# A change to a kernel

A Trainium2 kernel in raw Bass. Each change is traced through the code before it is run; then its result is given, and at the end why.

## The inputs

From the reference program:

~~~python
D_MODEL = 1024
BATCH = 1
SEQ = 2048
DEPTH = 1
MLA_HEADS = 8
MLA_Q_RANK = 256
MLA_KV_RANK = 128
MLA_NOPE_DIM = 64
MLA_ROPE_DIM = 32
MLA_QK_DIM = MLA_NOPE_DIM + MLA_ROPE_DIM
MLA_V_DIM = 64
MLA_WIDTH = MLA_HEADS * MLA_V_DIM
DSA_HEADS = 8
DSA_KV_HEADS = 2
DSA_HEAD_DIM = 64
DSA_WIDTH = DSA_HEADS * DSA_HEAD_DIM
DSA_ROT_DIM = DSA_HEAD_DIM // 4
IDX_HEADS = 8
IDX_DIM = 32
IDX_ROT_DIM = IDX_DIM // 4
INDEX_TOPK_MAX = 256
ROPE_THETA = 500000.0
Q_BLOCK = 128
NORM_EPS = 1e-6
IN_SPLITS = (
    MLA_Q_RANK, MLA_KV_RANK, MLA_ROPE_DIM, MLA_WIDTH,
    DSA_HEADS * DSA_HEAD_DIM, DSA_KV_HEADS * DSA_HEAD_DIM,
    DSA_KV_HEADS * DSA_HEAD_DIM, DSA_WIDTH,
    IDX_HEADS * IDX_DIM, IDX_DIM, IDX_HEADS,
    D_MODEL, D_MODEL,
)
D_IN = sum(IN_SPLITS)
N_MIXERS = 4
EPS = 1e-6
NEG = -1e30
BIG = 1e30
T5_BUCKETS = 32
T5_MAX_DIST = 128
ATTN_HEADS = 16
HEAD_DIM = D_MODEL // ATTN_HEADS
KV_HEADS = 4
GQA = ATTN_HEADS // KV_HEADS
SWA_WINDOW = 128
RWKV_HEAD = 64
def setup_inputs(seed=0):
    out = dict(first_inputs(seed))
    for name, value in second_inputs(seed + 1).items():
        if name != "x":
            out[name + "_2"] = value
    return out
def setup_inputs(seed=0):
    import zlib
    import numpy as np
    out = dict(_drawn_inputs(seed))
    spreads = {}
    factors = {'norm_gain': 8.0,
     'b_merge': 8.0,
     'mla_q_norm': 8.0,
     'mla_kv_norm': 8.0,
     'mla_q_gain': 8.0,
     'mla_k_gain': 8.0,
     'dsa_q_gain': 8.0,
     'dsa_k_gain': 8.0,
     'norm_g_2': 5.798,
     'a_sinks_2': 64.0}
    for name, (base, spread) in spreads.items():
        noise = np.random.default_rng([zlib.crc32(name.encode()), seed]).standard_normal(out[name].shape)
        drawn = base * np.exp(spread * noise) if base else spread * noise
        out[name] = __import__('jax').numpy.asarray(drawn.astype(out[name].dtype))
    for name, factor in factors.items():
        out[name] = (out[name] * factor).astype(out[name].dtype)
    return out
~~~

## The kernel

This version passes the check below. Parts that the changes do not touch are left out, as marked.

~~~python
import math
from contextlib import ExitStack
import numpy as np
import concourse.bass as bass
from concourse import mybir
from concourse.alu_op_type import AluOpType as ALU
F32 = mybir.dt.float32
F32R = mybir.dt.float32r
BF16 = mybir.dt.bfloat16
I32 = mybir.dt.int32
ACT = mybir.ActivationFunctionType
AX = mybir.AxisListType
P = 128
T = 2048
NT = T // P
D = 1024
KD = D // P
GT = 512
# ... lines 19 to 32 left out
WH, WKV, WG = 16, 4, 4
# ... lines 34 to 58 left out
def mm3(pe, out, l, r, start, stop):
    pe.matmul(out, l[0], r[1], start=start, stop=False)
    pe.matmul(out, l[1], r[0], start=False, stop=False)
    return pe.matmul(out, l[0], r[0], start=False, stop=stop)
# ... lines 63 to 91 left out
def stage_front(nc, sem, ident, a, h_dram, qkT, qbT, kbT, qiT, kiT, va, vb, wi, bias, mla):
# ... lines 93 to 96 left out
    S = 4
    stores_of = lambda z: 96 if BLOCKS[z % 6] == 5 else 32
    stored_until = lambda z: sum(stores_of(y) for y in range(z % S, z, S))
    with ExitStack() as c:
# ... lines 101 to 132 left out
        p_p = c.enter_context(nc.psum_tensor("b_p_p", [P, 2, GT], F32))
# ... lines 134 to 144 left out
        const_in, gain_in, pos_in, freq_made, w_hi, w_lo, trig_r, trig, ident_made = (
            sem(f"b_{n}") for n in ("const_in", "gain_in", "pos_in", "freq_made", "w_hi", "w_lo", "trig_r", "trig",
                                    "ident_made"))
# ... lines 148 to 813 left out
def stage_attention(nc, sem, tag, ident, layer, space):
    units = layer.units
    R, S = layer.small, layer.split_ring
# ... lines 817 to 827 left out
    BANKS = 6
    ring = lambda *use: turn_of[use] % BANKS
    n_sub = lambda n, s: 4 * n + s
    with ExitStack() as c:
# ... lines 832 to 834 left out
        shift = sb("shift", [P, R, 4])
        th = sb("th", [P, S, GT], F32R)
        tl = sb("tl", [P, S, GT], F32R)
        sums = sb("sums", [P, R, 2, 4])
# ... lines 839 to 845 left out
        scored, moved, shifted, exped, turned, hi_done, lo_done, multiplied, inverted, inv_turned, spread_done, weighed, out_done = (
# ... lines 847 to 849 left out
        stored, lowered, totaled = layer.stored, sem(f"{tag}_lowered"), sem(f"{tag}_totaled")
        n_s = [sum(-(-k // GT) for u in units[:n] for k in u["keys"]) for n in range(len(units) + 1)]
        output_read = weighed if layer.packed else out_done
        layer.setup(nc, sem, space, dict(exped=exped, inverted=inverted, multiplied=multiplied, moved=moved,
                                            lo_done=lo_done, n_b=n_b, n_s=n_s, scored=scored, turned=turned))
# ... lines 855 to 1066 left out
class Mla(Attention):
    scale = QK ** -0.5
    tag = "mla"
    def __init__(self, nc, qkT, va, oT, bias_job, at, lo_odd):
# ... lines 1071 to 1084 left out
        self.stored = [nc.alloc_semaphore(name=f"mla_stored{p}") for p in range(2)]
# ... lines 1086 to 1098 left out
        for stored, count in self.t_all:
# ... lines 1100 to 1170 left out
        return mm3(self.nc.tensor, out, q, k, start=True, stop=True)
# ... lines 1172 to 1183 left out
WIDE = 2 * GT
# ... lines 1185 to 1195 left out
def index_steps(tiles, chunks):
    order = gate_order()
    total = len(order) * KD
# ... lines 1199 to 1204 left out
    steps, given = [("W", 0), ("W", 1)], 0
# ... lines 1206 to 1221 left out
        before, after = tiles[n - 1] if n else None, tiles[n - 2] if n >= 2 else None
# ... lines 1223 to 1248 left out
class IndexInputs:
    def __init__(self, nc, space, at, qiT, kiT, wi, h_dram, w_in, b_merge):
# ... lines 1251 to 1260 left out
        self.k_in, self.bias_in, self.w_loaded = (nc.alloc_semaphore(name=f"i_{n}")
                                                  for n in ("k_in", "bias_in", "w_loaded"))
        self.q_in, self.h_in = ([nc.alloc_semaphore(name=f"i_{n}{x}") for x in range(count)]
                                for n, count in (("q_in", 2), ("h_in", NG)))
        self.g_stored = [nc.alloc_semaphore(name=f"i_g_stored{x}") for x in range(2)]
        self.m_stored, self.m_last = (nc.alloc_semaphore(name=f"i_m_{n}") for n in ("stored", "last"))
        self.w_hi, self.w_split = (nc.alloc_semaphore(name=f"i_{n}") for n in ("w_hi", "w_split"))
# ... lines 1268 to 1283 left out
    def load_h(self, sp, half, t0, t1):
        s = slice(t0, t1)
        sp.dma_start(self.hT[half][:, s].rearrange("p t k n -> p t (k n)").bitcast(F32), self.h_dram[half, :, s])\
            .then_inc(self.h_in[t0 // 4], 16)
# ... lines 1288 to 1306 left out
def stage_index(nc, sem, ident, given, space, mask, gates, after):
    with ExitStack() as c:
        sb = lambda n, s, d=F32: space(f"i_{n}", s, d)
        hT, q, k, w, bias_m, ws = given.hT, given.q, given.k, given.w, given.bias_m, given.ws
        k_in, q_in, h_in, bias_in, w_loaded = given.k_in, given.q_in, given.h_in, given.bias_in, given.w_loaded
# ... lines 1312 to 1336 left out
        p_s = c.enter_context(nc.psum_tensor("i_p_s", [P, 2, WIDE], F32))
        p_l = c.enter_context(nc.psum_tensor("i_p_l", [P, GT], F32))
        p_g = c.enter_context(nc.psum_tensor("i_p_g", [P, 3, GT], F32))
        filled, evacuated = (sem(f"i_{n}") for n in ("filled", "evacuated"))
        stored, g_stored, q_later = given.m_stored, given.g_stored, sem("i_q_later", 2)
        consts, scored, relued, summed, masked, started, signed, stepped, counted, turned, made, fixed = (
# ... lines 1343 to 1599 left out
class Dsa(Attention):
# ... lines 1601 to 1603 left out
    def __init__(self, nc, qbT, kbT, vb, mask, oT, early, late):
# ... lines 1605 to 1610 left out
        self.q_in, self.m_in, self.k_in = ([nc.alloc_semaphore(name=f"dsa_{n}{x}") for x in range(count)]
                                            for n, count in (("q_in", 2), ("m_in", 2), ("k_in", 2)))
        self.v_in = [nc.alloc_semaphore(name=f"dsa_v_in{x}") for x in range(2)]
        self.stored = [nc.alloc_semaphore(name=f"dsa_stored{p}") for p in range(2)]
# ... lines 1615 to 1640 left out
        sp.wait_ge(self.sems["moved"], self.sems["n_s"][KV * (t - 1)])
# ... lines 1642 to 1657 left out
    def sync_unit(self, sp, n):
        if n == 4 * KV:
            for p in range(2):
                sp.wait_ge(self.mla_stored[p], 16 * (NG * H // 2))
                sp.wait_ge(self.stored[p], 16 * KV)
# ... lines 1663 to 1674 left out
    def wait_all_read(self, eng):
        eng.wait_ge(self.sems["scored"], self.sems["n_s"][-1])
        eng.wait_ge(self.sems["turned"], self.sems["n_b"][-1])
        eng.wait_ge(self.sems["moved"], self.sems["n_s"][-1])
# ... lines 1679 to 1703 left out
class BiasJob:
# ... lines 1705 to 1708 left out
    def start(self, sem, ctx, ps):
# ... lines 1710 to 1712 left out
        self.loaded, self.product, self.filled = (sem(f"t_{n}") for n in ("loaded", "product", "filled"))
# ... lines 1714 to 1719 left out
    def wait_read(self, pe):
        pe.wait_ge(self.filled, 2)
    def vector(self, dve):
        v = self.nc.vector
        v.memset(self.row[:], NEG).then_inc(self.filled, 1)
        dve.wait_ge(self.filled, 1)
        dve.wait_ge(self.product, 1)
        v.tensor_scalar(self.row[:, P:2 * P], self.ps[:, P:2 * P], 1 / BAND_SCALE, None, ALU.mult)\
            .then_inc(self.filled, 1)
    def start_spread(self, sem):
        self.stored = sem("t_stored")
    def store(self, sp, piece):
        n = P // self.pieces
        sp.dma_start(self.spread[:, piece * n:(piece + 1) * n],
                     self.row[:].unsqueeze(1).broadcast_to([WH, n, 3 * P])).then_inc(self.stored, 16)
    def finish(self, sp):
        sp.wait_ge(self.stored, 16 * self.pieces)
BAND_SCALE = HD ** -0.5
UNITS = NT * WKV
CHUNKS = 3
# ... lines 1740 to 1749 left out
def band_block(n):
    m, d = divmod(n, 3)
    u = m - 6
    if d == 0 or not 0 <= u < UNITS or (u < WKV and d == 1):
        return None
    return u, d - 1
def block_index(u, j):
    return u if u < WKV else WKV + 2 * (u - WKV) + j
class FinalInputs:
    def __init__(self, nc, at, band, w_z, hT, oT):
        self.w_z, self.hT, self.oT, self.gain = w_z, hT, oT, band.gain
        self.zh, self.zl = (nc.alloc_sbuf_tensor_at(f"f_z{half}", [P, KD, D], F32R, offset=at + 2 * BAND_W * x)
                            for x, half in enumerate("hl"))
        self.hs = nc.alloc_sbuf_tensor_at("f_hs", [P, 2, 2, KD, 2 * P], F32R, offset=at + 4 * BAND_W)
        self.x = nc.alloc_sbuf_tensor_at("f_x", [P, 2, D], F32, offset=at + 6 * BAND_W)
        self.a = nc.alloc_sbuf_tensor_at("f_a", [P, KD, 2 * P], F32, offset=at + 6 * BAND_W + 8192)
        spare = [nc.alloc_sbuf_tensor_at(f"f_z_raw{x}", [P, D], F32, offset=at + 5 * BAND_W + 4096 * x) for x in range(4)]
# ... lines 1767 to 1773 stand in the diff
        for half in range(2):
# ... lines 1775 to 1780 stand in the diff
    n_slots = 3 * (UNITS + 7)
    uses = [("X", 0, 0), ("X", 0, 1)]
    for n in range(n_slots):
        if band_block(n) is not None:
            uses.append(("B",) + band_block(n))
        uses += band_turns(n)
    ring = {use: r for r, use in enumerate(uses)}
    with ExitStack() as c:
        space = Space(nc, (at + 6 * BAND_W + 8192, nc.sbuf_usable_end))
        sb = lambda n, s, d=F32: space(f"win_{n}", s, d)
        wh, wl, xt, gain, sink, x_in, const_in = (band.wh, band.wl, band.xt, band.gain, band.sink, band.x_in,
                                                  band.const_in)
# ... lines 1793 to 1797 left out
        kd = qs[:, 0, 0:WKV].bitcast(F32).rearrange("p g (a d) -> p g a d", a=2)
        kh = sb("kh", [P, WKV, 4, P], F32R)
        kl = sb("kl", [P, WKV, 4, P], F32R)
        v = sb("v", [P, 4, WKV, P], F32R)
        probs = sb("probs", [P, 3, 4, 2 * P])
        th = sb("th", [P, 3, 4, P], F32R)
        tl = sb("tl", [P, 3, 4, P], F32R)
        ot = sb("ot", [P, 2, GT])
        lower = sb("lower", [P, GT])
        sink8 = sb("sink8", [P, WH])
# ... lines 1808 to 1819 stand in the diff
         scored, moved, shifted, sink_shifted, exped, p_hi, multiplied, summed, inverted, normed, lowered,
         out_done) = (
            sem(f"win_{n}") for n in
            ("bias_in", "w_hi", "w_split", "x_hi", "projected", "k_dup", "v_hi", "q_hi",
             "evacuated", "turned", "k_hi", "scored", "moved", "shifted", "sink_shifted", "exped", "p_hi",
             "multiplied", "summed", "inverted", "normed", "lowered", "out_done"))
        x_normed = band.x_normed
        block = c.enter_context(nc.Block())
        last_slot, late = 12 * NT + 2, CHUNKS - 1
        raw = [probs[:, x].rearrange("p h k -> p (h k)") for x in range(3)] + [ot[:].rearrange("p a n -> p (a n)")]
        raw_of = lambda k: raw[k // 2][:, k % 2 * GT:(k % 2 + 1) * GT]
        tile_of = lambda u: u // WKV
# ... lines 1832 to 1836 left out
            eng.wait_ge(turned, ring[use] + 1)
        @block.sync
        def _(sp):
            def load_x(t):
                if t >= 2:
                    is_turned(sp, ("X", t - 2, 1))
# ... lines 1843 to 1849 stand in the diff
                    load_x(t)
                u = m - 2 * WKV
                if u >= 0:
                    t, g = divmod(u, WKV)
                    sp.wait_ge(out_done, u + 1)
                    sp.dma_start(oT[g * 4 * HD:(g + 1) * 4 * HD, t * P:(t + 1) * P].rearrange("(h d) t -> d h t", d=HD),
                                 ot[0:HD, u % 2].rearrange("p (h t) -> p h t", t=P)).then_inc(stored[u % 2], 16)
                for k in z_after.get(u, ()):
                    if k < 2:
# ... lines 1859 to 1878 stand in the diff
            toeplitz = flat.rearrange("h (q u) -> q h u", u=3 * P - 1)[:, :, 0:2 * P]
            pool.dma_start(b[:], toeplitz).then_inc(bias_in, 16)
            def store_x(t):
                for half in range(2):
                    free(pool, ("X", t, half))
# ... lines 1884 to 1902 stand in the diff
                nc.gpsimd.tensor_tensor(y, y, inv[:, u % 3].unsqueeze(2).broadcast_to([P, 4, 2 * P - first_key(u)]),
                                        ALU.mult).then_inc(normed, 1)
            pool.wait_ge(const_in, 32)
# ... lines 1906 to 1915 stand in the diff
                if g == 0 and 2 <= i + 1 < NT:
                    band.normalise_x(pool, i + 1, rs)
            for p in range(2):
                pool.wait_ge(x_stored[p], 32 * NT // 2)
        @block.tensor
        def _(pe):
            def turn(use):
# ... lines 1923 to 1927 left out
                elif kind == "K":
                    pe.wait_ge(k_dup, t + 1)
                    blocks = [kd[:, x].rearrange("p a d -> p (a d)") for x in range(4)]
                else:
                    pe.wait_ge(evacuated, CHUNKS * t + j // 2 + 2)
# ... lines 1933 to 1938 left out
            def project(t, ch, part):
                use = CHUNKS * t + ch
                if part == 0:
# ... lines 1942 to 1944 left out
                    if use >= 2:
                        pe.wait_ge(evacuated, use - 1)
                for k in (2 * part, 2 * part + 1):
                    if t == 0 and ch == late:
                        pe.wait_ge(w_split, k + 1)
                    last = mm3(nc.tensor, p_p[:, use % 2], (xh[:, t % 2, k], xl[:, t % 2, k]),
# ... lines 1951 to 1953 left out
            def score(u):
                t, g = divmod(u, WKV)
# ... lines 1956 to 1959 left out
                for half in range(2):
                    if u >= 1:
                        pe.wait_ge(moved, 4 * (u - 1) + 2 * half + 2)
                    for x in (2 * half, 2 * half + 1):
                        q, out = qT[:, 4 * g + x], p_s[:, half, x % 2, keys]
# ... lines 1965 to 1967 left out
            def turn_probs(u, j):
                r = ring["B", u, j]
                pe.wait_ge(normed, u + 1)
# ... lines 1971 to 1976 left out
            def values(u):
                t, g = divmod(u, WKV)
                blocks = [(1, t % 4)] if t == 0 else [(0, (t - 1) % 4), (1, t % 4)]
                pe.wait_ge(evacuated, CHUNKS * t + 1)
                if u >= 1:
                    pe.wait_ge(out_done, u)
                for n, (j, slot) in enumerate(blocks):
                    free(pe, ("B", u, j))
                    z = block_index(u, j) % 3
                    for half, src in enumerate((th, tl)):
# ... lines 1987 to 1992 stand in the diff
                i, s = divmod(n, 12)
                m, d = divmod(n, 3)
                if i < NT:
                    project(i, s // 4, s % 4)
                if d == 0 and 0 <= m - 7 < UNITS:
                    values(m - 7)
                if d == 0 and 0 <= m - 4 < UNITS:
                    score(m - 4)
                if band_block(n) is not None:
# ... lines 2002 to 2007 stand in the diff
                use = CHUNKS * t + ch
                act.wait_ge(projected, use + 1)
                p = p_p[:, use % 2]
                if ch == 0:
                    if t >= 1:
                        is_turned(act, ("Q", t - 1, 1))
# ... lines 2014 to 2017 left out
                    if t >= 4:
                        act.wait_ge(multiplied, WKV * (t - 2))
# ... lines 2020 to 2024 left out
                elif t >= 1:
# ... lines 2026 to 2028 left out
            def turn(use):
# ... lines 2030 to 2035 left out
                if kind == "X":
                    if t >= 2:
                        act.wait_ge(projected, CHUNKS * (t - 1))
                        act.wait_ge(x_stored[t % 2], 32 * (t // 2))
                    nc.scalar.activation(xh[:, t % 2, 4 * j:4 * j + 4], src, ACT.Copy).then_inc(x_hi, 1)
                elif kind == "K":
                    if t >= 3:
                        act.wait_ge(scored, 2 * WKV * (t - 1))
# ... lines 2044 to 2046 left out
                else:
                    if t >= 1:
                        act.wait_ge(scored, 2 * (WKV * (t - 1) + j) + 2)
# ... lines 2050 to 2057 left out
            def exponentials(u, half):
                act.wait_ge(shifted, u + 1)
                if half == 0:
                    if u >= 3:
                        act.wait_ge(summed, u - 2)
                    act.wait_ge(sink_shifted, u + 1)
                    nc.scalar.activation(e_sink[:, u % 3], sink_arg[:, u % 3], ACT.Exp)
                for x in (2 * half, 2 * half + 1):
                    y = probs[:, u % 3, x, first_key(u):]
                    nc.scalar.activation(y, y, ACT.Exp, bias=shift[:, u % 3, x:x + 1], scale=BAND_SCALE,
                                         accum_out=sums[:, u % 3, x:x + 1]).then_inc(exped, 1)
# ... lines 2069 to 2075 left out
            act.wait_ge(const_in, 32)
            def round_z(k):
                if k == 0:
                    act.wait_ge(projected, CHUNKS * NT)
                act.wait_ge(final.z_in[k], 16)
                nc.scalar.activation(final.zh[:, k], final.z_raw[k], ACT.Copy,
                                     scale=gain[:, k:k + 1]).then_inc(z_hi, 1)
            for k in range(KD):
                act.wait_ge(w_in_done[k // 2], 16)
                nc.scalar.activation(wh[late][:, k], raw_of(k), ACT.Copy, scale=gain[:, k:k + 1]).then_inc(w_hi, 1)
# ... lines 2086 to 2101 left out
        def _(dve):
            def evacuate(t, ch):
# ... lines 2104 to 2111 left out
                nc.vector.tensor_tensor(lo, src.rearrange("p (h d) -> p h d", d=HD), hi.bitcast(F32),
                                        ALU.subtract).then_inc(evacuated, 1)
            def turn(use):
# ... lines 2115 to 2123 left out
                elif kind == "K":
# ... lines 2125 to 2128 left out
                elif j % 2:
                    is_turned(dve, use)
                    if t >= 1:
                        dve.wait_ge(scored, 2 * (WKV * (t - 1) + j) + 2)
# ... lines 2133 to 2138 left out
            def largest(u):
                g, k0 = u % WKV, first_key(u)
# ... lines 2141 to 2144 left out
                for x in range(4):
                    dve.wait_ge(scored, 2 * u + x // 2 + 1)
                    nc.vector.tensor_tensor_reduce(
                        out=probs[:, u % 3, x, k0:], in0=p_s[:, x // 2, x % 2, k0:], in1=b[:, 4 * g + x, k0:],
                        scale=1.0, scalar=sink8[:, 4 * g + x:4 * g + x + 1], op0=ALU.add, op1=ALU.max,
                        accum_out=maxes[:, u % 3, x:x + 1]).then_inc(moved, 1)
                if u >= 3:
                    dve.wait_ge(exped, 4 * (u - 3) + 4)
                    dve.wait_ge(sink_shifted, u - 2)
# ... lines 2154 to 2163 stand in the diff
                if u >= 2:
                    dve.wait_ge(stored[u % 2], 16 * (u // 2))
                nc.vector.tensor_tensor(ot[0:HD, u % 2], p_o[0:HD], lower[0:HD], ALU.add).then_inc(out_done, 1)
            for use in (("X", 0, 0), ("X", 0, 1)):
                turn(use)
            dve.wait_ge(const_in, 32)
            nc.vector.tensor_scalar(sink8[:], sink[:], 1 / BAND_SCALE, None, ALU.mult)
            dve.drain()
            def split_z(k):
                dve.wait_ge(z_hi, k + 1)
                nc.vector.scalar_tensor_tensor(out=final.zl[:, k], in0=final.z_raw[k], scalar=gain[:, k:k + 1],
                                               in1=final.zh[:, k].bitcast(F32), op0=ALU.mult,
                                               op1=ALU.subtract).then_inc(z_lo, 1)
            for k in range(KD):
                dve.wait_ge(w_hi, k + 1)
# ... lines 2179 to 2181 left out
            for n in range(n_slots + 1):
# ... lines 2183 to 2188 left out
                if n and n % 4 == 0 and n <= 12 * NT:
                    use = n // 4 - 1
                    evacuate(use // CHUNKS, use % CHUNKS)
                if d == 0 and 0 <= m - 4 < UNITS:
                    largest(m - 4)
                if d == 0 and 0 <= m - 7 < UNITS:
                    join(m - 7)
                if d == 1 and 0 <= m - 5 < UNITS:
# ... lines 2197 to 2200 left out
class BandInputs:
    def __init__(self, nc, ctx, at, x1, gain, sinks, w_qkv):
        self.x1, self.gain_dram, self.sinks, self.w_qkv = x1, gain, sinks, w_qkv
        self.gain = ctx.enter_context(nc.sbuf_tensor("win_gain", [P, KD], F32))
        self.sink = ctx.enter_context(nc.sbuf_tensor("win_sink", [P, WH], F32))
        self.wh, self.wl = ([nc.alloc_sbuf_tensor_at(f"win_w{half}{ch}", [P, KD, GT], F32R,
                                                     offset=at + BAND_W * (2 * ch + x)) for ch in range(CHUNKS)]
                            for x, half in enumerate("hl"))
        self.xt = nc.alloc_sbuf_tensor_at("win_xt", [P, 2, D], F32, offset=at + 2 * CHUNKS * BAND_W)
        self.const_in = nc.alloc_semaphore(name="win_const_in")
        self.x_in = [nc.alloc_semaphore(name=f"win_x_in{x}") for x in range(2)]
        self.x1_stored = [nc.alloc_semaphore(name=f"m_stored{x}") for x in range(2)]
        self.x_normed = nc.alloc_semaphore(name="win_x_normed")
        self.nc = nc
    def load_consts(self, sp):
        sp.dma_start(self.gain[:], self.gain_dram).then_inc(self.const_in, 16)
        sp.dma_start(self.sink[:], self.sinks.partition_broadcast(P)).then_inc(self.const_in, 16)
# ... lines 2218 to 2224 left out
class MergeInputs:
    def __init__(self, nc, at, oaT, obT, gates, w_branch):
# ... lines 2227 to 2241 left out
        self.w_hi, self.w_lo, self.gated, self.o_hi, self.o_lo = (
            nc.alloc_semaphore(name=f"m_{n}") for n in ("w_hi", "w_lo", "gated", "o_hi", "o_lo"))
        self.o_in = [nc.alloc_semaphore(name=f"m_o_in{x}") for x in range(2)]
        self.w_in = [nc.alloc_semaphore(name=f"m_w_in{x}") for x in range(2 * KD)]
# ... lines 2246 to 2251 left out
    def gate_first(self, pool):
        for y in range(2):
            pool.wait_ge(self.o_in[y], 32)
            self.nc.gpsimd.tensor_tensor(self.o[:, y], self.o[:, y], self.gate[:, y], ALU.mult).then_inc(self.gated, 1)
        pool.wait_ge(self.gated, 2)
    def round_first(self, act):
        act.wait_ge(self.w_in[0], 16)
        self.nc.scalar.activation(self.bh[:, 0].rearrange("p x k f -> p (x k f)"), self.place(0),
                                  ACT.Copy).then_inc(self.w_hi, 1)
        for y in range(2):
            act.wait_ge(self.gated, y + 1)
            self.nc.scalar.activation(self.oh[:, y], self.o[:, y], ACT.Copy).then_inc(self.o_hi, 1)
    def split_first(self, dve):
        dve.wait_ge(self.w_hi, 1)
        hi, lo = (x[:, 0].rearrange("p x k f -> p (x k f)") for x in (self.bh, self.bl))
        self.nc.vector.tensor_tensor(lo, self.place(0), hi.bitcast(F32), ALU.subtract).then_inc(self.w_lo, 1)
# ... lines 2268 to 2281 left out
def stage_merge(nc, sem, given, gates, w_out, residual, out, rs, at, band):
    GO = 2 * P
    n_groups = T // GO
    KO = 4
    with ExitStack() as c:
# ... lines 2287 to 2292 left out
        w_hi, w_lo, gated, o_hi, o_lo = given.w_hi, given.w_lo, given.gated, given.o_hi, given.o_lo
# ... lines 2294 to 2301 left out
        p_y = c.enter_context(nc.psum_tensor("m_p_y", [P, 2, 2, GT], F32))
# ... lines 2303 to 2305 left out
        stored, inverted = band.x1_stored, sem("m_inverted")
        (branched, weighed, summed, a_hi, a_lo, filled, added, squared, meaned, rooted) = (
            sem(f"m_{n}") for n in ("branched", "weighed", "summed", "a_hi", "a_lo", "filled", "added", "squared",
                                    "meaned", "rooted"))
# ... lines 2310 to 2422 left out
        def _(act):
# ... lines 2424 to 2439 left out
            def square(t):
                act.wait_ge(added, t + 1)
                if t >= 1:
                    act.wait_ge(squared, t)
                else:
                    act.wait_ge(w_lo, 2 * KD)
                nc.scalar.activation(junk[:], x[:, t % 2], ACT.Square, accum_out=ss[:, t:t + 1]).then_inc(squared, 1)
                act.wait_ge(meaned, t + 1)
                nc.scalar.activation(sd[:, t:t + 1], ms[:, t:t + 1], ACT.Sqrt).then_inc(rooted, 1)
            def round_band(ch):
                if ch == 0:
                    act.wait_ge(band.const_in, 32)
# ... lines 2452 to 2475 left out
        def _(pool):
# ... lines 2477 to 2480 left out
            pool.wait_ge(inverted, 2)
# ... lines 2482 to 2484 left out
        def _(dve):
            def split_weights(n):
                dve.wait_ge(w_hi, n + 1)
                hi, lo = halves_of(n)
                nc.vector.tensor_tensor(lo, given.place(n), hi.bitcast(F32), ALU.subtract).then_inc(w_lo, 1)
            def gate_group(g):
                for y in range(2):
                    dve.wait_ge(o_in[y], 32 * (g + 1))
                    nc.vector.tensor_tensor(o[:, y], o[:, y], gate[:, y], ALU.mult).then_inc(gated, 1)
            def weigh(g, f):
# ... lines 2495 to 2500 left out
                if g >= 1:
                    dve.wait_ge(a_lo, 4 * (g - 1) + f // 2 + 1)
                else:
                    dve.wait_ge(w_lo, early)
                nc.vector.tensor_tensor(merged[:, f], y[:, 0], y[:, 1], ALU.add).then_inc(summed, 1)
            def split_a(g):
                for q in range(4):
                    dve.wait_ge(a_hi, 4 * g + q + 1)
                    y = slice(2 * q, 2 * q + 2)
                    nc.vector.tensor_tensor(al[:, y], merged[:, y], ah[:, y].bitcast(F32),
                                            ALU.subtract).then_inc(a_lo, 1)
            def add(t):
                dve.wait_ge(x_in[t % 2], 16 * (t // 2 + 1))
                dve.wait_ge(filled, t + 1)
                nc.vector.tensor_tensor(x[:, t % 2], p_y[:, t % 2].rearrange("p a b -> p (a b)"), x[:, t % 2],
                                        ALU.add).then_inc(added, 1)
            def mean(t):
                dve.wait_ge(squared, t + 1)
                nc.vector.tensor_scalar(ms[:, t:t + 1], ss[:, t:t + 1], 1.0 / D, EPS, ALU.mult,
                                        ALU.add).then_inc(meaned, 1)
            def invert(t):
                dve.wait_ge(rooted, t + 1)
                nc.vector.reciprocal(rs[:, t:t + 1], sd[:, t:t + 1]).then_inc(inverted, 1)
# ... lines 2524 to 2543 left out
            for g in range(1, n_groups + 1):
# ... lines 2545 to 2551 left out
                add(2 * g - 2)
                mean(2 * g - 2)
                add(2 * g - 1)
# ... lines 2555 to 2559 left out
                mean(2 * g - 1)
                invert(2 * g - 1)
def stage_final(nc, sem, given, x1, w_out, final_gain, out, at):
    GO = 2 * P
    n_groups = T // GO
    BANKS = KD // 2
# ... lines 2566 to 2572 stand in the diff
        ah = sb("ah", [P, KD, GO], F32R)
        al = sb("al", [P, KD, GO], F32R)
# ... lines 2575 to 2590 stand in the diff
        def _(sp):
            def load_h(g):
                if g >= 2:
                    sp.wait_ge(z_made, BANKS * (g - 1))
                given.load_h(sp, g)
            def load_a(g):
                if g >= 1:
                    sp.wait_ge(a_lo, BANKS * g)
                given.load_a(sp, g)
            def load_r(t):
                if t >= 2:
                    sp.wait_ge(stored[t % 2], 16 * (t // 2))
                sp.dma_start(x[:, t % 2], x1[rows(t), :]).then_inc(r_in[t % 2], 16)
            def store(t):
                sp.wait_ge(done, t + 1)
                sp.dma_start(out[rows(t), :], x[:, t % 2]).then_inc(stored[t % 2], 16)
            for k in range(KD):
                if k >= slots:
                    sp.wait_ge(w_lo, k - slots + 1)
                sp.dma_start(raw[k % slots], w_out[rows(k), :]).then_inc(w_in[k], 16)
            load_a(1)
            sp.wait_ge(w_lo, KD)
            sp.dma_start(f_gain[:], final_gain.partition_broadcast(P)).then_inc(const_in, 16)
            load_r(0)
            load_r(1)
            for t in range(NT):
                if t % 2 == 0 and t // 2 + 2 < n_groups:
                    load_h(t // 2 + 2)
                    load_a(t // 2 + 2)
                store(t)
                if t + 2 < NT:
                    load_r(t + 2)
            for p in range(2):
                sp.wait_ge(stored[p], 16 * NT // 2)
        @block.tensor
# ... lines 2626 to 2638 stand in the diff
                if t >= 2:
                    pe.wait_ge(added, t - 1)
                for half in range(2):
                    for k in range(KD):
                        if half == 0:
                            pe.wait_ge(a_lo, BANKS * g + k // 2 + 1)
                            if t == 0:
                                pe.wait_ge(w_lo, k + 1)
                        last = mm3(nc.tensor, p_y[:, t % 2, half], (ah[:, k, s], al[:, k, s]),
                                   [w[:, k, half * GT:(half + 1) * GT] for w in (oh, ol)], start=k == 0,
                                   stop=k == KD - 1)
                last.then_inc(filled, 1)
# ... lines 2651 to 2655 left out
                multiply(2 * g + 1)
        @block.scalar
        def _(act):
            def silu(g):
                for b in range(BANKS):
                    n = BANKS * g + b
# ... lines 2662 to 2668 stand in the diff
                for b in range(BANKS):
                    act.wait_ge(gated, BANKS * g + b + 1)
                    nc.scalar.activation(ah[:, 2 * b:2 * b + 2], a[:, 2 * b:2 * b + 2], ACT.Copy).then_inc(a_hi, 1)
            def square(t):
                act.wait_ge(added, t + 1)
                if t >= 1:
                    act.wait_ge(squared, t)
                nc.scalar.activation(junk[:], x[:, t % 2], ACT.Square, accum_out=ss[:, t:t + 1]).then_inc(squared, 1)
                act.wait_ge(meaned, t + 1)
# ... lines 2678 to 2680 left out
            for k in range(KD):
                act.wait_ge(w_in[k], 16)
                nc.scalar.activation(oh[:, k], raw[k % slots], ACT.Copy).then_inc(w_hi, 1)
# ... lines 2684 to 2693 left out
        def _(pool):
            for n in range(BANKS * n_groups):
                g, b = divmod(n, BANKS)
                if b == 0:
                    pool.wait_ge(a_in, 16 * (g + 1))
                pool.wait_ge(opened, n + 1)
                y = a[:, 2 * b:2 * b + 2]
                nc.gpsimd.tensor_tensor(y, y, z[:, n % 2], ALU.mult).then_inc(gated, 1)
        @block.vector
        def _(dve):
            def split_a(g):
                for b in range(BANKS):
                    dve.wait_ge(a_hi, BANKS * g + b + 1)
                    y = slice(2 * b, 2 * b + 2)
                    nc.vector.tensor_tensor(al[:, y], a[:, y], ah[:, y].bitcast(F32), ALU.subtract).then_inc(a_lo, 1)
            def add(t):
                dve.wait_ge(r_in[t % 2], 16 * (t // 2 + 1))
                dve.wait_ge(filled, t + 1)
                nc.vector.tensor_tensor(x[:, t % 2], p_y[:, t % 2].rearrange("p a b -> p (a b)"), x[:, t % 2],
                                        ALU.add).then_inc(added, 1)
                dve.wait_ge(squared, t + 1)
                nc.vector.tensor_scalar(ms[:, t:t + 1], ss[:, t:t + 1], 1.0 / D, EPS, ALU.mult,
                                        ALU.add).then_inc(meaned, 1)
# ... lines 2717 to 2723 left out
            for k in range(KD):
                dve.wait_ge(w_hi, k + 1)
                nc.vector.tensor_tensor(ol[:, k], raw[k % slots], oh[:, k].bitcast(F32),
                                        ALU.subtract).then_inc(w_lo, 1)
            dve.wait_ge(const_in, 16)
# ... lines 2729 to 2736 left out
def program(nc, a, out):
    with ExitStack() as c:
        sem = Sems(nc)
# ... lines 2740 to 2750 left out
        ident = c.enter_context(nc.sbuf_tensor("ident", [P, P], F32))
        rs = c.enter_context(nc.sbuf_tensor("rs_2", [P, NT], F32))
# ... lines 2753 to 2772 left out
        w_in, qkv = a["a_w_in_2"][0], (WH + 2 * WKV) * HD
        band_space = c.enter_context(ExitStack())
        band = BandInputs(nc, band_space, -(-(nc.sbuf_base + 128) // 64) * 64, x1, a["norm_g_2_p"], a["a_sinks_2"][0],
                          a["w_qkv_p"])
        at = -(-nc.sbuf_base // 64) * 64
        merge_in = MergeInputs(nc, at + 11 * BAND_W, oaT, obT, gates, a["w_branch_p"])
        final = FinalInputs(nc, at, band, w_in[:, qkv:qkv + D], h2T, o2T)
        dsa.merge_in, dsa.index_in, dsa.mla_stored, merge_in.ob_stored = merge_in, index_in, mla.stored, dsa.stored
        stage_attention(nc, sem, "dsa", ident, dsa, dsa_space)
# ... lines 2782 to 2787 stand in the diff
        sem.end_stage()
def front_layouts(given):
    by_part = lambda x, n: np.ascontiguousarray(x.reshape(n, P).T)
    w = given["w_in"][0]
    packed = np.zeros((3, KD, P, GT), w.dtype)
    for part, (columns, _) in enumerate(PARTS):
# ... lines 2794 to 2797 left out
    qkv = np.stack([given["a_w_in_2"][0][:, c0:c0 + n] for c0, n in columns]).reshape(CHUNKS * KD // 2, 2, P, GT)
    qkv = np.ascontiguousarray(qkv.transpose(0, 2, 1, 3).reshape(CHUNKS * KD // 2, P, 2 * GT))
# ... lines 2800 to 2813 left out
    given = {name: np.ascontiguousarray(inputs[name]) for name in _INS}
# ... lines 2815 to 2825 left out
~~~

## The check

Each version is built for the chip and then run in the instruction-level simulator with its race detector on. The run must end, and the outputs must be finite and agree with the reference within bounds. A version can fail by a data race, a semaphore race, a deadlock, NaN or inf, wrong values, a read of memory that it has not written, or a refusal by the build. The simulator fills memory that was never written with NaN and refuses most reads of bytes that still belong to an earlier tile.

## Change 1, to the kernel above

~~~diff
--- before.py
+++ after.py
@@ -1767,7 +1767,11 @@
         self.z_raw = [self.x[:, 0], self.x[:, 1]] + [y[:] for y in spare] + [self.x[:, 0], self.x[:, 1]]
         self.z_in = [nc.alloc_semaphore(name=f"f_z_in{k}") for k in range(KD)]
         self.h_in = [nc.alloc_semaphore(name=f"f_h_in{x}") for x in range(2)]
-        self.a_in = nc.alloc_semaphore(name="f_a_in")
+        self.a_in, self.z_made = (nc.alloc_semaphore(name=f"f_{n}") for n in ("a_in", "z_made"))
+        self.o_stored = [nc.alloc_semaphore(name=f"win_stored{x}") for x in range(2)]
+    def z_products(self, tensor, out, f, k, g, start):
+        return mm3(tensor, out, [w[:, k, f * P:(f + 1) * P] for w in (self.zh, self.zl)],
+                   (self.hs[:, g % 2, 0, k], self.hs[:, g % 2, 1, k]), start=start, stop=k == KD - 1)
     def load_z(self, sp, k):
         sp.dma_start(self.z_raw[k], self.w_z[k * P:(k + 1) * P, :]).then_inc(self.z_in[k], 16)
     def load_h(self, sp, g):
@@ -1775,6 +1779,8 @@
             sp.dma_start(self.hs[:, g % 2, half].bitcast(F32), self.hT[half, :, :, g * 2 * P:(g + 1) * 2 * P])\
                 .then_inc(self.h_in[g % 2], 16)
     def load_a(self, sp, g):
+        for stored in self.o_stored:
+            sp.wait_ge(stored, 16 * WKV * (g + 1))
         sp.dma_start(self.a[:], self.oT.rearrange("(k p) t -> p k t", p=P)[:, :, g * 2 * P:(g + 1) * 2 * P])\
             .then_inc(self.a_in, 16)
 def stage_banded(nc, sem, ident, x1, rs, band, spread, hT, oT, at, final):
@@ -1808,12 +1814,12 @@
         maxes, shift, sink_arg, e_sink, sums, total = (
             sb(n, [P, 3, 4]) for n in ("maxes", "shift", "sink_arg", "e_sink", "sums", "total"))
         inv = sb("inv", [P, 3, 4])
-        p_p = c.enter_context(nc.psum_tensor("win_p_p", [P, 2, GT], F32))
+        p_p = final.p_z[:, 0:2].rearrange("p b f t -> p b (f t)")
         p_t = c.enter_context(nc.psum_tensor("win_p_t", [P, 3, GT], F32))
-        p_s = c.enter_context(nc.psum_tensor("win_p_s", [P, 2, 2, 2 * P], F32))
+        p_s = final.p_z[:, 2:4]
         p_o = c.enter_context(nc.psum_tensor("win_p_o", [P, GT], F32))
         w_in_done = sem("win_w_in", KD // 2)
-        x_stored, stored = (sem(f"win_{n}", 2) for n in ("x_stored", "stored"))
+        x_stored, stored = sem("win_x_stored", 2), final.o_stored
         z_hi, z_lo = sem("win_z_hi"), sem("win_z_lo")
         released = sem("win_released", 3)
         (bias_in, w_hi, w_split, x_hi, projected, k_dup, v_hi, q_hi, evacuated, turned, k_hi,
@@ -1843,7 +1849,7 @@
                 band.load_x(sp, t)
             for n in range(KD // 2):
                 sp.dma_start(raw[n], band.w_qkv[late * KD // 2 + n]).then_inc(w_in_done[n], 16)
-            z_after = {52: (0, 1), 58: (2, 3, 4, 5), 59: (6, 7)}
+            z_after = {52: (0, 1), 56: (2, 3, 4, 5), 59: (6, 7)}
             for m in range(2 * WKV + UNITS):
                 t = m // WKV + 2
                 if m % WKV == 0 and t < NT:
@@ -1859,20 +1865,17 @@
                         is_turned(sp, ("X", NT - 1, 1))
                     elif k == 2:
                         sp.wait_ge(projected, CHUNKS * NT)
+                        for p in range(2):
+                            sp.wait_ge(x_stored[p], 32 * NT // 2)
+                        final.load_h(sp, 0)
                     elif k >= 6:
                         sp.wait_ge(z_lo, k - 5)
                     final.load_z(sp, k)
                 if u == 60:
-                    for p in range(2):
-                        sp.wait_ge(x_stored[p], 32 * NT // 2)
-                        sp.wait_ge(stored[p], 64)
-                    final.load_h(sp, 0)
                     final.load_a(sp, 0)
                 if u == UNITS - 1:
                     sp.wait_ge(z_lo, 6)
                     final.load_h(sp, 1)
-            for p in range(2):
-                sp.wait_ge(stored[p], 16 * UNITS // 2)
         @block.gpsimd
         def _(pool):
             flat = spread.rearrange("h r u -> h (r u)")[:, P - 1:P - 1 + P * (3 * P - 1)]
@@ -1884,19 +1887,6 @@
                 for half, src in ((0, xh), (1, xl)):
                     pool.dma_start(hT[half, :, :, t * P:(t + 1) * P], src[:, t % 2].bitcast(F32))\
                         .then_inc(x_stored[t % 2], 16)
-            def sink_argument(u):
-                h = 4 * (u % WKV)
-                pool.wait_ge(shifted, u + 1)
-                if u >= 3:
-                    pool.wait_ge(exped, 4 * (u - 3) + 4)
-                nc.gpsimd.tensor_tensor(sink_arg[:, u % 3], sink[:, h:h + 4], shift[:, u % 3], ALU.add)\
-                    .then_inc(sink_shifted, 1)
-            def add_sinks(u):
-                pool.wait_ge(exped, 4 * u + 4)
-                if u >= 3:
-                    pool.wait_ge(inverted, u - 2)
-                nc.gpsimd.tensor_tensor(total[:, u % 3], sums[:, u % 3], e_sink[:, u % 3], ALU.add)\
-                    .then_inc(summed, 1)
             def normalise(u):
                 pool.wait_ge(inverted, u + 1)
                 y = probs[:, u % 3, :, first_key(u):]
@@ -1906,10 +1896,7 @@
             store_x(0)
             for m in range(UNITS + 5):
                 i, g = divmod(m, WKV)
-                if 0 <= m - 4 < UNITS:
-                    sink_argument(m - 4)
                 if 0 <= m - 5 < UNITS:
-                    add_sinks(m - 5)
                     normalise(m - 5)
                 if g == 2 and i + 1 < NT:
                     store_x(i + 1)
@@ -1987,6 +1974,19 @@
                         last = nc.tensor.matmul(p_o[:], v[:, slot, g], src[:, z], start=n + half == 0,
                                                 stop=half == 1 and n == len(blocks) - 1)
                 last.then_inc(multiplied, 1)
+            def open_first(b, k):
+                if k == 0 and b == 0:
+                    pe.wait_ge(evacuated, CHUNKS * NT)
+                    pe.wait_ge(final.h_in[0], 32)
+                elif k == 0:
+                    pe.wait_ge(moved, 4 * UNITS)
+                pe.wait_ge(z_lo, k + 1)
+                for f in (2 * b, 2 * b + 1):
+                    last = final.z_products(nc.tensor, final.p_z[:, f, 0], f, k, 0, start=k == 0)
+                if k == KD - 1:
+                    last.then_inc(final.z_made, 1)
+            z_at = {200: ((0, 0), (0, 1)), 203: ((0, 2), (1, 0), (1, 1), (1, 2)), 206: ((0, 3), (1, 3), (0, 4), (1, 4)),
+                    209: ((0, 5), (1, 5)), 212: ((0, 6), (1, 6), (0, 7), (1, 7))}
             turn(("X", 0, 0))
             turn(("X", 0, 1))
             for n in range(n_slots):
@@ -2002,6 +2002,8 @@
                     turn_probs(*band_block(n))
                 for use in band_turns(n):
                     turn(use)
+                for b, k in z_at.get(n, ()):
+                    open_first(b, k)
         @block.scalar
         def _(act):
             def evacuate(t, ch):
@@ -2154,10 +2156,16 @@
                 dve.wait_ge(moved, 4 * u + 4)
                 nc.vector.tensor_scalar(shift[:, u % 3], maxes[:, u % 3], -BAND_SCALE, None,
                                         ALU.mult).then_inc(shifted, 1)
+                dve.wait_ge(shifted, u + 1)
+                nc.vector.tensor_tensor(sink_arg[:, u % 3], sink[:, 4 * g:4 * g + 4], shift[:, u % 3], ALU.add)\
+                    .then_inc(sink_shifted, 1)
             def invert(u):
+                dve.wait_ge(exped, 4 * u + 4)
+                if u >= 3:
+                    dve.wait_ge(inverted, u - 2)
+                    dve.wait_ge(normed, u - 2)
+                nc.vector.tensor_tensor(total[:, u % 3], sums[:, u % 3], e_sink[:, u % 3], ALU.add).then_inc(summed, 1)
                 dve.wait_ge(summed, u + 1)
-                if u >= 3:
-                    dve.wait_ge(normed, u - 2)
                 nc.vector.reciprocal(inv[:, u % 3], total[:, u % 3]).then_inc(inverted, 1)
             def join(u):
                 dve.wait_ge(lowered, u + 1)
@@ -2566,7 +2574,7 @@
     with ExitStack() as c:
         space = Space(nc, (at + 6 * BAND_W + 16384, nc.sbuf_usable_end))
         sb = lambda n, s, d=F32: space(f"f_{n}", s, d)
-        zh, zl, hs, a, x, h_in, a_in = given.zh, given.zl, given.hs, given.a, given.x, given.h_in, given.a_in
+        a, x, h_in, a_in, z_made = given.a, given.x, given.h_in, given.a_in, given.z_made
         oh = sb("oh", [P, KD, D], F32R)
         ol = sb("ol", [P, KD, D], F32R)
         z = sb("z", [P, 2, 2, GO])
@@ -2575,16 +2583,18 @@
         f_gain = sb("f_gain", [P, D])
         junk = sb("junk", [P, D], BF16)
         ss, ms, sd, fs = (sb(n, [P, NT]) for n in ("ss", "ms", "sd", "fs"))
-        p_z = c.enter_context(nc.psum_tensor("f_p_z", [P, BANKS, 2, GO], F32))
+        p_z = given.p_z
         p_y = c.enter_context(nc.psum_tensor("f_p_y", [P, 2, 2, GT], F32))
         w_in = sem("f_w_in", KD)
         r_in, stored = (sem(f"f_{n}", 2) for n in ("r_in", "stored"))
-        (const_in, w_hi, w_lo, z_made, opened, gated, a_hi, a_lo, filled, added, squared, meaned,
+        (const_in, w_hi, w_lo, opened, gated, a_hi, a_lo, filled, added, squared, meaned,
          rooted, done) = (
-            sem(f"f_{n}") for n in ("const_in", "w_hi", "w_lo", "z_made", "opened", "gated",
+            sem(f"f_{n}") for n in ("const_in", "w_hi", "w_lo", "opened", "gated",
                                     "a_hi", "a_lo", "filled", "added", "squared", "meaned", "rooted", "done"))
         block = c.enter_context(nc.Block())
         rows = lambda t: slice(t * P, (t + 1) * P)
+        place_z = lambda g, b: (p_z[:, b] if g else p_z[:, 2 * b:2 * b + 2, 0] if b < 2 else
+                                p_y[:, 1, b - 2].rearrange("p (f t) -> p f t", f=2))
         raw = [x[:, 0], x[:, 1], f_gain[:]]
         slots = len(raw)
         @block.sync
@@ -2626,13 +2636,12 @@
         def _(pe):
             def open_group(g):
                 pe.wait_ge(h_in[g % 2], 32 * (g // 2 + 1))
-                for b in range(BANKS):
+                for b in range(0 if g else 2, BANKS):
                     if g >= 1:
                         pe.wait_ge(opened, BANKS * (g - 1) + b + 1)
                     for f in (2 * b, 2 * b + 1):
                         for k in range(KD):
-                            last = mm3(nc.tensor, p_z[:, b, f % 2], [w[:, k, f * P:(f + 1) * P] for w in (zh, zl)],
-                                       (hs[:, g % 2, 0, k], hs[:, g % 2, 1, k]), start=k == 0, stop=k == KD - 1)
+                            last = given.z_products(nc.tensor, place_z(g, b)[:, f % 2], f, k, g, start=k == 0)
                     last.then_inc(z_made, 1)
             def multiply(t):
                 g, s = t // 2, slice(t % 2 * P, (t % 2 + 1) * P)
@@ -2662,7 +2671,7 @@
                     act.wait_ge(z_made, n + 1)
                     if n >= 2:
                         act.wait_ge(gated, n - 1)
-                    nc.scalar.activation(z[:, n % 2], p_z[:, b], ACT.Silu).then_inc(opened, 1)
+                    nc.scalar.activation(z[:, n % 2], place_z(g, b), ACT.Silu).then_inc(opened, 1)
             def round_a(g):
                 if g >= 1:
                     act.wait_ge(filled, 2 * g)
@@ -2782,6 +2791,7 @@
         sem.end_stage()
         stage_merge(nc, sem, merge_in, gates, a["w_out"][0], a["x"][0], x1, rs, at, band)
         sem.end_stage()
+        final.p_z = c.enter_context(nc.psum_tensor("f_p_z", [P, 4, 2, 2 * P], F32))
         stage_banded(nc, sem, ident, x1, rs, band, spread, h2T, o2T, at, final)
         sem.end_stage()
         stage_final(nc, sem, final, x1, a["a_w_out_2"][0], a["final_g_2"], out[0], at)
~~~

### Trace

**Step 1. Inventory, in diff order.**
- FinalInputs: `z_made` and `o_stored` ("win_stored0/1") become persistent semaphores; `z_products` is added.
- `load_a(g)` now waits `16 * WKV * (g + 1)` on both `o_stored`.
- Banded PSUM: `p_p` and `p_s` become views of `final.p_z`; `stored` becomes `final.o_stored`.
- SP: z loads 2..5 move from unit 58 to 56; `load_h(0)` and the `x_stored` waits move there; the final `stored` wait is removed.
- Pool: `sink_argument` and `add_sinks` are removed and reappear on DVE in `largest` and `invert`.
- PE: `open_first` runs at slots 200 to 212.
- Final: `place_z`, `open_group(0)` from b=2, `p_z` shared.
- Program: `final.p_z` is allocated before the banded stage.

**Step 2. PSUM space.** `p_z` is [P,4,2,256] fp32, 2048 B per index, so 4 banks. Banded adds `p_t` (3) and `p_o` (1), giving 8. Final adds `p_y` [P,2,2,512], 4 banks, giving 8. `p_p` is banks 0 and 1 as [P,2,512]; `p_s` is banks 2 and 3 as [P,2,2,256]. Both keep their old shapes.

**Step 3. Do interleaved accumulation groups clear each other?** `open_first(b, k)` writes `final.p_z[:, f, 0]` for f=2b, 2b+1: b=0 uses banks 0 and 1, b=1 uses 2 and 3. The Trainium skill's PSUM page states that `first_mm` clears bits over the whole bank on the quadrants written, so two open groups that both use it may not share a bank and quadrant. Here four open groups have four banks. In `open_group`, f=4 finishes all k before f=5 starts in the same bank. This is safe.

**Step 4. Are banks 0..3 free?** Projections stop when i reaches 16, at n=192. At 200, `evacuated >= 48` covers the last `p_p` reader. At 203, (1,0) waits `moved >= 256`, all of `largest(63)`'s reads. `score(63)` is at n=201, before 203 on PE, so that wait forms no cycle. p_s stays unused by PE scores afterwards.

**Step 5. Operands of `open_first`.** `hs[:, 0]` occupies 4 to 5 BAND_W, formerly `wh[2]`. SP waits `projected >= 48` before `load_h(0)`. It also waits both `x_stored >= 256`, eight stores of 32 per parity, so hT is complete. PE waits `h_in[0] >= 32`. The spare raw buffers lie in 5 to 6 BAND_W and collide with `wl[2]`, which SP's wait `projected >= 48` frees, and with `hs[:, 1]`, whose load waits `z_lo >= 6`. `z_lo` k+1 implies `zh[k]` too, because DVE waited `z_hi`.

**Step 6. Can PE and SP deadlock?** `load_h(0)` needs `out_done >= 57`, produced after `values(56)` at n=189, before 200. Pool's `store_x(15)` comes at m=58 after `normalise(53)`, also early. z 6 and 7 need `out_done >= 60`, `values(59)` at n=198, and PE wants them only at 212. `values(63)` is at n=210. The slots in which DVE and ACT call `split_z` and `round_z` are left out, so that part of the cycle test cannot be finished; the printed lines show no cycle.

**Step 7. Sink work on DVE.** `largest(u)` already waits `exped` 4(u-3)+4 before its shift, which covers ACT's read of `sink_arg[u-3]`. The new add waits `shifted >= u+1`, so the same-engine read is guarded. `invert(u)` waits `exped >= 4u+4`, which follows `e_sink` on ACT's in-order queue. It then waits `inverted >= u-2` for `total` and `normed >= u-2` for `inv`, and `summed >= u+1` before the reciprocal. All waits removed from Pool have a replacement.

**Step 8. z_made and place_z.** Slot 212 runs (0,7) then (1,7): z_made reaches 1, then 2. In final, b=2,3 bring it to 4. Silu for g=0 reads banks 0-1, 2-3, then `p_y[:,1,0]` and `p_y[:,1,1]`, matching the writers. `multiply(0)` waits `a_lo` up to 4, hence `gated` 4 and `opened` 4, before `multiply(1)` overwrites `p_y[:,1]`. Group 1 writes bank b after `opened >= b+1`; bank 1 was read by silu 0 and banks 2 and 3 by silu 1. At g=7, z_made totals 32, as silu expects.

**Step 9. Counts in `load_a`.** Group g covers units 8g..8g+7, so 4(g+1) stores per parity, 64(g+1). For g=0 that is 64, for g=7 it is 512 = 32·16. Could a later store fill the count? DVE waits `stored[u % 2] >= 16 * (u // 2)` before producing unit u, so one store per parity is in flight. The DRAM reads are ordered.

**Step 10. What else did the removed end wait protect?** The stores of units 62 and 63 read `ot[:, 0]` and `ot[:, 1]`. The last DVE waits are `16 * 31`, covering units 60 and 61 only. After the deletion no one in the banded stage waits for the last two. Does final reuse those bytes?

**Step 11. Addresses.** BAND_W is 8·512·4 = 16384. Banded space starts at 6 BAND_W + 8192. The five allocations left out presumably are xh, xl, b, qs and qT; by their uses they total 8192+8192+16384+8192+8192 = 49152. Then kh, kl, v add 24576, probs 12288, th and tl 12288. `ot` starts at 98304, that is 6 BAND_W + 106496. Final starts at 6 BAND_W + 16384: oh and ol 65536, z 4096, ah and al 16384, f_gain 4096, total 90112, so `junk` starts at 6 BAND_W + 106496. It covers `ot[:, 0]`, and `ss` comes next under `ot[:, 1]`. The five unseen sizes are inferred.

**Step 12. Is `junk`'s first write ordered?** `square(0)` waits `added >= 1`, then writes `junk` and `ss`. Its chain goes through `filled`, `a_lo`, `w_lo`, `r_in[0]`. The `o_stored` waits by then are 64, 128 and at most 192; 512 is asked only by `load_a(7)` at t=10. `r_in[0]` comes from a later SP DMA, but the DMA page of the Trainium skill says completion is not FIFO per issuing engine. So, unless the later SP DMAs behind `w_in` and `r_in[0]` supply the order, nothing printed orders ACT's write after unit 62's store has read `ot`. In real time the store probably ended long before; the end-of-block behaviour and `end_stage` are unseen.

**Step 13. Weighing.** PSUM sharing, the counters and the moved sink work close. The open place is the lost wait on the last two output stores, whose source bytes `junk` and `ss` appear to reuse. The race detector would be expected to report it, unless a stage boundary or its DMA queue model supplies the missing order. A slot misplacement of `split_z` is a lesser, unseen risk. The forecast is a data race, with a substantial chance of a pass.

Verdict before the run: it fails with a data race (chance of passing: 50 in 100).

### Result

The version passed the check. It also gave the right result on a Trainium2 chip.

## Why change 1 passed

A near version failed with a data race:

~~~text
PsumBankConflict: PSUM bank conflict (core 0): Activation READ(f_p_z) and the earlier PE WRITE(f_p_z) both use PSUM bank 0, partitions 0-31, and nothing orders them: the earlier instruction is PE instruction #15112 and engine Activation is only synchronized with PE instructions through #15095.
Prior Instruction I-41834 :  PE Matmult out=[dt.float32@f_p_z_set+256:[[2048, 128], [1, 256]]] in=[dt.float32r@f_hs_21682_set+1280:[[8192, 128], [1, 256]], dt.float32r@f_zl_21681_set+5632:[[8192, 128], [1, 128]]] start_tensor_calc=False stop_tensor_calc=False tile_size=(128, 128) tile_position=(0, 0) 
[cut]
~~~

From that version to this one:

~~~diff
--- before.py
+++ after.py
@@ -1770,6 +1770,6 @@
         self.a_in, self.z_made = (nc.alloc_semaphore(name=f"f_{n}") for n in ("a_in", "z_made"))
         self.o_stored = [nc.alloc_semaphore(name=f"win_stored{x}") for x in range(2)]
-    def z_products(self, tensor, f, k, g, start):
-        return mm3(tensor, self.p_z[:, f % 4, f // 4], [w[:, k, f * P:(f + 1) * P] for w in (self.zh, self.zl)],
+    def z_products(self, tensor, out, f, k, g, start):
+        return mm3(tensor, out, [w[:, k, f * P:(f + 1) * P] for w in (self.zh, self.zl)],
                    (self.hs[:, g % 2, 0, k], self.hs[:, g % 2, 1, k]), start=start, stop=k == KD - 1)
     def load_z(self, sp, k):
@@ -1983,5 +1983,5 @@
                 pe.wait_ge(z_lo, k + 1)
                 for f in (2 * b, 2 * b + 1):
-                    last = final.z_products(nc.tensor, f, k, 0, start=k == 0)
+                    last = final.z_products(nc.tensor, final.p_z[:, f, 0], f, k, 0, start=k == 0)
                 if k == KD - 1:
                     last.then_inc(final.z_made, 1)
@@ -2594,4 +2594,6 @@
         block = c.enter_context(nc.Block())
         rows = lambda t: slice(t * P, (t + 1) * P)
+        place_z = lambda g, b: (p_z[:, b] if g else p_z[:, 2 * b:2 * b + 2, 0] if b < 2 else
+                                p_y[:, 1, b - 2].rearrange("p (f t) -> p f t", f=2))
         raw = [x[:, 0], x[:, 1], f_gain[:]]
         slots = len(raw)
@@ -2640,5 +2642,5 @@
                     for f in (2 * b, 2 * b + 1):
                         for k in range(KD):
-                            last = given.z_products(nc.tensor, f, k, g, start=k == 0)
+                            last = given.z_products(nc.tensor, place_z(g, b)[:, f % 2], f, k, g, start=k == 0)
                     last.then_inc(z_made, 1)
             def multiply(t):
@@ -2670,5 +2672,5 @@
                     if n >= 2:
                         act.wait_ge(gated, n - 1)
-                    nc.scalar.activation(z[:, n % 2], p_z[:, 2 * (b % 2):2 * (b % 2) + 2, b // 2], ACT.Silu).then_inc(opened, 1)
+                    nc.scalar.activation(z[:, n % 2], place_z(g, b), ACT.Silu).then_inc(opened, 1)
             def round_a(g):
                 if g >= 1:
~~~

The tightest place is group 0 in the final stage. Silu reads `p_z[:, 2 * b:2 * b + 2, 0]` for b=0 while PE is already computing b=2, because `open_group(0)` takes no `opened` wait. `place_z` sends b=2 and b=3 to `p_y[:, 1, b - 2]`, two banks outside `p_z`. Silu of b=0 and b=1 therefore never shares a bank with those products.

The near version wrote `self.p_z[:, f % 4, f // 4]`. For f=4 that is bank 0, second half. The message agrees: output offset 256, zl offset 5632 = 5·1024 + 4·128, so f=4, k=5. It is the 17th matmul of that chain, which fits #15112 against a synchronised #15095. The reader is likely the Silu of b=0. Different columns do not help: the Trainium skill's PSUM page puts collisions at bank × quadrant, and the message applies the same rule.

Reuse of `p_y[:, 1]` is closed too. `multiply(0)` waits `a_lo` up to 4, which needs `gated` 4 and `opened` 4, before `multiply(1)` writes there. Group 1 overwrites `p_z` bank b only after `opened >= b+1`. Inside the banded stage, four open chains hold four banks, behind `evacuated >= 48` and `moved >= 256`.

The trace in hindsight. Step 13 turned step 12's "nothing printed orders ACT's write" into the forecast, resting on step 11's address. The byte sum recounts correctly, but five allocations were inferred, and the stage boundary `sem.end_stage()` is not shown. The run reported no race there. Which mechanism orders the two, or whether the bytes differ, the printed code does not say. The last `o_stored` wait, 512 in `load_a(7)`, comes too late to be the answer, as the step said. A right output on the chip shows no harm in that run, not an order.

An undetermined order should have weighed less than a named race in step 13. Steps 12 and 13 did name the end of the block and `end_stage` as unseen; both stand between the store and `junk`, and what they drain is not printed.

Step 8 closed the real risk, matching writers to readers in `p_y[:, 1]`, but did not ask why b=2 may run beside Silu of b=0. Having no wait is safe only because of the separate banks. The other counts hold.

To carry over. When a change starts accumulation groups earlier and repacks them in PSUM, list for each unwaited matmul the bank it writes and the banks the concurrent ScalarE or VectorE reads span. Disjoint columns of one bank and quadrant still conflict.
